# A change to a kernel

A Trainium2 kernel in Tile. Each change is traced through the code before it is run; then its result is given, and at the end why.

## The inputs

From the reference program:

~~~python
D_MODEL = 1024
BATCH = 1
SEQ = 512
DEPTH = 1
CTX_LEN = 256
GRID_W = 64
MIX_WIDTH = D_MODEL
FOURIER_WIDTH = MIX_WIDTH // 2
LRU_WIDTH = MIX_WIDTH // 2
FOURIER_HEADS = 8
FOURIER_HEAD_DIM = FOURIER_WIDTH // FOURIER_HEADS
LRU_HEADS = 8
LRU_HEAD_DIM = LRU_WIDTH // LRU_HEADS
IN_WIDTH = FOURIER_WIDTH + 2 * LRU_WIDTH
CONV_W = 4
LRU_C = 8.0
PEER_HEADS = 8
PEER_NKEYS = 128
PEER_EXPERTS = PEER_NKEYS * PEER_NKEYS
PEER_KEY_HALF = 128
PEER_TOPK = 16
PEER_CHUNK = 128
N_MOD = 6
EPS = 1e-6
kernel_name = 'hybrid_fnet_rglru_peer_block'
_drawn_inputs = setup_inputs
def setup_inputs(seed: int = 0) -> dict:
    key = jax.random.key(seed)
    ks = jax.random.split(key, 24)
    D = D_MODEL
    def nrm(k, shape, scale):
        return jax.random.normal(k, shape, jnp.float32) * scale
    u = jax.random.uniform(ks[14], (DEPTH, 2, LRU_WIDTH), jnp.float32, minval=0.9, maxval=0.999)
    a0 = u ** (1.0 / LRU_C)
    return {
        'x': nrm(ks[0], (BATCH, SEQ, D), 1.0),
        'c': nrm(ks[1], (BATCH, D), 1.0),
        'ctx': nrm(ks[2], (BATCH, CTX_LEN, D), 1.0),
        'c_ctx': nrm(ks[3], (D,), 1.0),
        'w_mod': nrm(ks[4], (DEPTH, D, N_MOD * D), 0.5 * D ** -0.5),
        'b_mod': nrm(ks[5], (DEPTH, N_MOD * D), 0.02),
        'norm1_g': 1.0 + nrm(ks[6], (DEPTH, D), 0.02),
        'w_in': nrm(ks[7], (DEPTH, D, IN_WIDTH), D ** -0.5),
        'conv_w': nrm(ks[8], (DEPTH, CONV_W, LRU_WIDTH), CONV_W ** -0.5),
        'conv_b': nrm(ks[9], (DEPTH, LRU_WIDTH), 0.02),
        'lru_w_a': nrm(ks[10], (DEPTH, 2, LRU_HEADS, LRU_HEAD_DIM, LRU_HEAD_DIM), LRU_HEAD_DIM ** -0.5),
        'lru_b_a': nrm(ks[11], (DEPTH, 2, LRU_WIDTH), 0.02),
        'lru_w_x': nrm(ks[12], (DEPTH, 2, LRU_HEADS, LRU_HEAD_DIM, LRU_HEAD_DIM), LRU_HEAD_DIM ** -0.5),
        'lru_b_x': nrm(ks[13], (DEPTH, 2, LRU_WIDTH), 0.02),
        'lru_lambda': jnp.log(a0) - jnp.log1p(-a0),
        'fourier_out_g': 1.0 + nrm(ks[15], (DEPTH, FOURIER_WIDTH), 0.02),
        'lru_out_g': 1.0 + nrm(ks[16], (DEPTH, LRU_WIDTH), 0.02),
        'w_out': nrm(ks[17], (DEPTH, MIX_WIDTH, D), MIX_WIDTH ** -0.5),
        'norm2_g': 1.0 + nrm(ks[18], (DEPTH, D), 0.02),
        'peer_w_q': nrm(ks[19], (DEPTH, D, PEER_HEADS * 2 * PEER_KEY_HALF), D ** -0.5),
        'peer_sub_keys': nrm(ks[20], (DEPTH, PEER_HEADS, 2, PEER_NKEYS, PEER_KEY_HALF), PEER_KEY_HALF ** -0.5),
        'peer_u': nrm(ks[21], (DEPTH, PEER_EXPERTS, D), D ** -0.5),
        'peer_v': nrm(ks[22], (DEPTH, PEER_EXPERTS, D), PEER_HEADS ** -0.5),
        'final_norm_g': 1.0 + nrm(ks[23], (D,), 0.02),
    }
def setup_inputs(seed=0):
    import zlib
    import numpy as np
    out = dict(_drawn_inputs(seed))
    spreads = {}
    factors = {'ctx': 3.404,
     'norm1_g': 7.05,
     'conv_b': 7.899,
     'lru_b_a': 27.992,
     'lru_b_x': 24.215,
     'fourier_out_g': 22.073,
     'lru_out_g': 53.708,
     'norm2_g': 28.134,
     'final_norm_g': 25.378}
    for name, (base, spread) in spreads.items():
        noise = np.random.default_rng([zlib.crc32(name.encode()), seed]).standard_normal(out[name].shape)
        drawn = base * np.exp(spread * noise) if base else spread * noise
        out[name] = __import__('jax').numpy.asarray(drawn.astype(out[name].dtype))
    for name, factor in factors.items():
        out[name] = (out[name] * factor).astype(out[name].dtype)
    return out
~~~

## The kernel

This version passes the check below. Parts that the changes do not touch are left out, as marked.

~~~python
from contextlib import ExitStack
import numpy as np
import concourse.bass as bass
import concourse.tile as tile
from concourse import mybir
F32 = mybir.dt.float32
F32R = mybir.dt.float32r
F16 = mybir.dt.float16
U32 = mybir.dt.uint32
I32 = mybir.dt.int32
AF = mybir.ActivationFunctionType
ALU = mybir.AluOpType
P = 128
T = 512
C = 256
L = C + T
ND = 8
NB = 4
# ... lines 19 to 22 left out
NCAND = 50
TC = 16
TG = 96
TD = T - TG
NCH = TD // TC
NSP = 4
NV0 = 2
JG = 8
NG = P // JG
V_BMOD, V_N1, V_N2, V_FN, V_CW, V_CB, V_BA, V_BX, V_LAM, V_FG, V_LG = (
    0, 48, 56, 64, 72, 88, 92, 100, 108, 116, 120)
NV = 124
NBUF = 35
NACT = 20
NW = 8
def build(tc, xT, ctxT, c2, c2t, vecs, wm, wsh_d, wu, wf, wg, wgate, wo, wq, keys, u, v, urow, vrow,
          dft, c64, alt, sel, eye, out, dbg=None):
    nc = tc.nc
    dbg = dbg or {}
    V, S, G, PE = nc.vector, nc.scalar, nc.gpsimd, nc.tensor
    es = ExitStack()
    cpool = es.enter_context(tc.tile_pool(name="const", bufs=1))
    xpool = es.enter_context(tc.tile_pool(name="xres", bufs=1))
    raws = es.enter_context(tc.tile_pool(name="raw", bufs=2))
    wspl = es.enter_context(tc.tile_pool(name="wsplit", bufs=2))
    psum = es.enter_context(tc.tile_pool(name="psum", bufs=1, space=bass.MemoryType.PSUM))
    dpool = es.enter_context(tc.tile_pool(name="dram", bufs=1, space=bass.MemoryType.DRAM))
    def act(o, i, f, bias=None, scale=None):
        kw = {}
        if bias is not None:
            kw["bias"] = bias
        if scale is not None:
            kw["scale"] = scale
        return S.activation(o, i, f, **kw)
    def after(ins, prev, why):
        if prev is not None:
            tc.add_manual_dep(ins, prev.name,
                              mybir.DependencyInfo(mybir.DependencyClass.NoSync,
                                                   mybir.DependencyReason.DATA), reason=why)
    last = [None]
    def traced():
        return nc.cur_bb.bb.instructions
    def in_order(first, engines):
        ins = traced()
        k = next(n for n in reversed(range(len(ins))) if ins[n] is first)
        prev = {}
        for i in list(ins[k:]):
# ... lines 70 to 75 stand in the diff
        last[0] = ins
    def pst(tag="ps", n=512, dt=F32):
        return psum.tile([P, n], dt, tag=tag, name="ps_" + tag, bufs={"ps": 5, "pm": 1, "pa": 2}[tag])
    def load(ap, st=""):
        t = raws.tile([P, 2048], F32, tag="raw" + st, name="raw")
        nc.sync.dma_start(t, ap)
        return t
    lo_ins = [None]
    def split(dst, src, lo_eng=None):
        act(dst[0], src, AF.Copy)
        lo_ins[0] = (lo_eng or V).tensor_tensor(dst[1], src, dst[0].bitcast(F32), op=ALU.subtract).ins
        return dst
    def split_w(raw, h, lo_eng=None, st=""):
        return split((wspl.tile([P, 1024], F32R, tag="whi" + st, name="whi"),
                      wspl.tile([P, 1024], F32R, tag="wlo" + st, name="wlo")),
                     raw[:, h * 1024:(h + 1) * 1024], lo_eng)
    def mm3(ps, a, b, start, stop):
        PE.matmul(ps, a[0], b[0], start=start, stop=False)
        PE.matmul(ps, a[0], b[1], start=False, stop=False)
        PE.matmul(ps, a[1], b[0], start=False, stop=stop)
    def cut(pair, sl):
        return pair[0][:, sl], pair[1][:, sl]
    vec = cpool.tile([P, NV], F32, name="vec")
    first_load = nc.sync.dma_start(vec, vecs).ins
    ones = cpool.tile([P, P], F32, name="ones")
    V.memset(ones, 1.0)
    epst = cpool.tile([P, 1], F32, name="epst")
    V.memset(epst, EPS)
    mods = cpool.tile([P, 48], F32, name="mods")
    modc = cpool.tile([P, 16], F32, name="modc")
    def rsqrt(r, m, ss, n):
        tact(r, ss, AF.Abs_reciprocal_sqrt, bias=epst, scale=1.0 / n)
        V.tensor_scalar(m, ss, 1.0 / n, EPS, op0=ALU.mult, op1=ALU.add)
        V.scalar_tensor_tensor(m, m, -0.5, r, op0=ALU.mult, op1=ALU.mult)
        V.tensor_tensor(m, m, r, op=ALU.mult)
        V.scalar_tensor_tensor(r, m, 1.5, r, op0=ALU.add, op1=ALU.mult)
    x2 = [xpool.tile([P, T], F32, name=f"x{d}") for d in range(ND)]
    p1 = ExitStack()
    bp = p1.enter_context(tc.tile_pool(name="b", bufs=NBUF))
    p1c = p1.enter_context(tc.tile_pool(name="p1c", bufs=1))
    def bt(dt=F32, n=L):
        return bp.tile([P, n], dt, tag="b", name="b")
    def bt2(n):
        return bt(F32R, n), bt(F32R, n)
    cc = cpool.tile([P, ND, 2], F32, name="cc")
    nc.sync.dma_start(cc, c2t)
    sil = [p1c.tile([P, 1024], F32, name="sil"), p1c.tile([P, 1024], F32, tag="t4k", name="t4k")]
    for z in range(2):
        nc.sync.dma_start(sil[z], bass.AP(tensor=c2.tensor, offset=c2.offset + z * 1024, ap=[[0, P], [1, 1024]]))
    i2 = cpool.tile([2, 2], F32, name="i2")
    nc.sync.dma_start(i2, eye[0:2, 0:2])
    xn = [bt() for d in range(ND)]
    wsc = {}
    def load_sc(w):
        if w < 2:
            t = load(wm[w], "U")
            wsc[2 * w], wsc[2 * w + 1] = t[:, :1024], t[:, 1024:]
        else:
            for b, tag in enumerate(("whiU", "wloU")):
# ... lines 135 to 159 stand in the diff
    for z in range(2):
        for q in range(2):
            sg = bt(F32, 512)
            o = sil[z][:, q * 512:(q + 1) * 512]
            tact(sg, o, AF.Sigmoid)
            V.tensor_tensor(o, o, sg, op=ALU.mult)
# ... lines 166 to 211 stand in the diff
    shv = shT.rearrange("p (d z) -> p z d", z=2)
    hx = []
    def shift_mm(n, ds):
        for d in ds:
            PE.matmul(shp[n][:2], cc[:, d, :], wsh[d, n], start=(d == 0), stop=(d == ND - 1))
        if d == ND - 1:
            act(shr[n][:2], shp[n][:2], AF.Copy)
    def shift_cols(n):
        for d in range(4 * n, 4 * n + 4):
            PE.matmul(shT[:, 2 * d:2 * d + 2], shr[n][:2, d % 4 * P:(d % 4 + 1) * P], i2, start=True, stop=True)
# ... lines 222 to 227 stand in the diff
        hx.append(split(bt2(L), xn[d]))
        if "hx" in dbg:
            nc.sync.dma_start(dbg["hx"][d], xn[d])
    pss0 = [(pst(), pst()) for h in range(2)]
    def u_mm(pss, wps, d):
        for h in range(2):
# ... lines 234 to 241 stand in the diff
    u_mm(pss0, wpu, 0)
    shift_mm(1, range(4, ND))
    u_mm(pss0, wpu, 1)
    shift_cols(1)
    for d in range(4, ND):
# ... lines 247 to 281 stand in the diff
        for j in range(4):
            cw = vec[:, V_CW + 4 * j + k:V_CW + 4 * j + k + 1]
            cb = vec[:, V_CB + k:V_CB + k + 1]
            if j == 0:
                V.tensor_scalar(yc, pc[:, 0:C], cw, cb, op0=ALU.mult, op1=ALU.add)
                V.tensor_scalar(yx, px[:, :, 0:64], cw, cb, op0=ALU.mult, op1=ALU.add)
            else:
                V.scalar_tensor_tensor(yc, pc[:, j:j + C], cw, yc, op0=ALU.mult, op1=ALU.add)
# ... lines 290 to 338 stand in the diff
                    V.tensor_tensor_scan(r, a, xi, 0.0, op0=ALU.mult, op1=ALU.add)
                    hsum.append(r)
# ... lines 341 to 409 stand in the diff
            ps = pst()
            for t4 in range(4):
                a = cut(fs[t4], slice(k * P, (k + 1) * P))
                mm3(ps[:, :256], a, cut(dsb[s], slice(t4 * 256, (t4 + 1) * 256)), t4 == 0, t4 == 3)
            if s == 0:
                for t4 in range(4):
                    a = cut(fs[t4], slice(k * P, (k + 1) * P))
# ... lines 417 to 424 stand in the diff
        act(bs, pB[:, :256], AF.Copy)
        Y = bt(F32, 512)
# ... lines 427 to 470 stand in the diff
            nc.sync.dma_start(out[d], x2[d])
        es.close()
        return
    hp = es.enter_context(tc.tile_pool(name="h2", bufs=1))
    ap_ = es.enter_context(tc.tile_pool(name="acts", bufs=3))
    pt0 = ExitStack()
    tp = pt0.enter_context(tc.tile_pool(name="tmp", bufs=4))
    A2 = hp.tile([P, ND], F32, name="A2")
    V.tensor_scalar(A2, mods[:, 32:40], 1.0, None, op0=ALU.add)
    V.tensor_tensor(A2, A2, vec[:, V_N2:V_N2 + 8], op=ALU.mult)
    eyeR = hp.tile([P, P], F32R, name="eyeR")
    G.dma_start(eyeR, eye)
    def tmp():
        return tp.tile([P, T], F32, tag="sq", name="sq")
    def rms1024(tmp, sl, n):
        ss = pst("pa")
        for d in range(ND):
            sq = tmp()
            act(sq[:, :n], x2[d][:, sl], AF.Square)
            PE.matmul(ss[:, :n], ones, sq[:, :n], start=(d == 0), stop=(d == ND - 1))
        r = tmp()
        m = tmp()
        rsqrt(r[:, :n], m[:, :n], ss[:, :n], 1024)
        return r[:, :n]
    r = rms1024(tmp, slice(0, T), T)
    h2 = []
    for d in range(ND):
        xn = tmp()
        V.tensor_tensor(xn, x2[d], r, op=ALU.mult)
        act(xn, xn, AF.Identity, bias=mods[:, 24 + d:25 + d], scale=A2[:, d:d + 1])
        h2.append(split((hp.tile([P, T], F32R, name=f"h2h{d}"), hp.tile([P, T], F32R, name=f"h2l{d}")), xn))
        if "h2" in dbg:
            nc.sync.dma_start(dbg["h2"][d], xn)
    pt0.close()
    gx = tc.tile_pool(name="gx", bufs=1)
    gxp = es.enter_context(gx)
    eidx = gxp.tile([P, P], I32, name="eidx")
    gw = gxp.tile([P, P], F32, name="gw")
    dots = gxp.tile([P, P], F32, name="dots")
    pt = ExitStack()
    tpool = pt.enter_context(tc.tile_pool(name="tok", bufs=1))
    pq = ExitStack()
    qp = pq.enter_context(tc.tile_pool(name="q", bufs=2))
    def transposed(n):
        return tpool.tile([P, T], F16, name=n)
    posT, i1T, i2T, ghT, glT = (transposed(n) for n in ("posT", "i1T", "i2T", "ghT", "glT"))
    M = qp.tile([P, 4, 2, 8, 16], F32, name="M", bufs=1)
    I = qp.tile([P, 4, 2, 8, 16], U32, name="I", bufs=1)
    SC = qp.tile([P, 4, 8, 16], F32, name="SC", bufs=1)
    PO = qp.tile([P, 4, 8, 16], U32, name="PO", bufs=1)
    def top16(src, n, vals, idx):
        V.max(vals[:, 0:8], src)
        V.max_index(idx[:, 0:8], vals[:, 0:8], src)
        rest = qp.tile([P, n], F32, tag=f"rest{n}", name="rest")
        V.match_replace(rest, vals[:, 0:8], src, -3.4e38)
        V.max(vals[:, 8:16], rest)
        V.max_index(idx[:, 8:16], vals[:, 8:16], rest)
    for h in range(8):
        raw = load(wq[h])
        kraw = qp.tile([P, 256], F32, tag="kraw", name="kraw")
        nc.sync.dma_start(kraw, keys[h])
        kp = split((qp.tile([P, 256], F32R, tag="khi", name="khi"),
                    qp.tile([P, 256], F32R, tag="klo", name="klo")), kraw, G)
        for p in range(2):
            wp = split_w(raw, p, G)
            ps = pst()
            for d in range(ND):
                mm3(ps, cut(wp, slice(d * P, (d + 1) * P)), h2[d], d == 0, d == ND - 1)
            qT = split((qp.tile([P, T], F32R, tag="qhi", name="qhi"),
                        qp.tile([P, T], F32R, tag="qlo", name="qlo")), ps)
            ps = pst()
            for t4 in range(4):
                sl = slice(t4 * P, (t4 + 1) * P)
                mm3(ps[:, sl], cut(qT, sl), cut(kp, slice(p * P, (p + 1) * P)), True, True)
            sc = qp.tile([P, T], F32, tag="sc", name="sc")
            act(sc, ps, AF.Copy)
            for t4 in range(4):
                top16(sc[:, t4 * P:(t4 + 1) * P], P, M[:, t4, p, h], I[:, t4, p, h])
# ... lines 549 to 551 left out
        for a in range(8):
            n = ROWLEN[a]
            V.tensor_tensor(cand[:, :, START[a]:START[a] + n], s2[:, :, 0:n],
                            s1[:, :, a:a + 1].to_broadcast([P, 4, n]), op=ALU.add)
        V.tensor_tensor(cand[:, :, 42:50], s1[:, :, 8:16], s2[:, :, 0:1].to_broadcast([P, 4, 8]), op=ALU.add)
        for t4 in range(4):
            top16(cand[:, t4], NCAND, SC[:, t4, h], PO[:, t4, h])
# ... lines 559 to 561 left out
    V.tensor_tensor(EX, SCv, SCv[:, :, 0:1].to_broadcast([P, 32, 16]), op=ALU.subtract)
    act(EX, EX, AF.Exp)
    V.tensor_reduce(Z, EX, axis=mybir.AxisListType.X, op=ALU.add)
    V.reciprocal(Z, Z)
# ... lines 566 to 570 left out
    V.tensor_tensor(GL, EXv, GH, op=ALU.subtract)
# ... lines 572 to 579 left out
    r1T = qp.tile([P, T], F16, name="r1T", bufs=1)
    r2T = qp.tile([P, T], F16, name="r2T", bufs=1)
    for dst, src in ((posT, lambda a: PH[:, a]), (r1T, lambda a: IH[:, a, 0]), (r2T, lambda a: IH[:, a, 1]),
                     (ghT, lambda a: GH[:, a]), (glT, lambda a: GL[:, a])):
        ps = pst()
        for a in range(4):
            PE.matmul(ps[:, a * P:(a + 1) * P], src(a), ident, start=True, stop=True)
        act(dst, ps, AF.Copy)
    def gather_idx(dst, rT, base, terms, cond, op):
        acc = pst("pm")
        n = len(terms)
        for k, (c, thr) in enumerate(terms):
            if c is None:
                PE.matmul(acc, selt[:, base + k], rT, start=(k == 0), stop=(k == n - 1))
                continue
            ps = pst()
            PE.matmul(ps, selt[:, base + k], rT, start=True, stop=True)
            t = qp.tile([P, T], F16, tag="lk", name="lk")
            V.scalar_tensor_tensor(t, cond, float(thr), ps, op0=op, op1=ALU.mult)
            PE.matmul(acc, ident, t, start=(k == 0), stop=(k == n - 1))
        act(dst, acc, AF.Copy)
    gather_idx(i1T, r1T, 0, [(None, 0)] + [(1, START[a]) for a in range(1, 16)], posT, ALU.is_ge)
    bT = qp.tile([P, T], F16, name="bT", bufs=1)
    V.tensor_scalar(bT, posT, 40.0, None, op0=ALU.subtract)
    V.scalar_tensor_tensor(bT, posT, 42.0, bT, op0=ALU.is_ge, op1=ALU.mult)
    V.tensor_tensor(bT, posT, bT, op=ALU.subtract)
    for a in range(1, 8):
        m = qp.tile([P, T], F16, tag="lk", name="lk")
        V.tensor_scalar(m, posT, float(START[a]), float(ROWLEN[a - 1]), op0=ALU.is_ge, op1=ALU.mult)
        V.tensor_tensor(bT, bT, m, op=ALU.subtract)
    gather_idx(i2T, r2T, 16, [(1, b) for b in range(16)], bT, ALU.is_equal)
    ps = pst()
    PE.matmul(ps[:, 0:P], i1T[:, 0:P], ident, start=True, stop=True)
    PE.matmul(ps[:, P:2 * P], i2T[:, 0:P], ident, start=True, stop=True)
    e2 = qp.tile([P, P], F32, name="e2", bufs=1)
    act(e2, ps[:, P:2 * P], AF.Copy)
    V.scalar_tensor_tensor(eidx, ps[:, 0:P], 128.0, e2, op0=ALU.mult, op1=ALU.add)
    pq.close()
    po = ExitStack()
    op_ = po.enter_context(tc.tile_pool(name="oh", bufs=2))
    iof = raws.tile([P, P, TC], F32, tag="raw", name="iof")
    G.iota(iof, pattern=[[1, P], [0, TC]], base=0, channel_multiplier=0, allow_small_or_imprecise_dtypes=True)
# ... lines 622 to 624 left out
    for ch in range(NCH):
        sl = slice(TG + ch * TC, TG + (ch + 1) * TC)
        def row(t):
            return t[:, sl][:, None, :].to_broadcast([P, P, TC])
        X0 = op_.tile([P, P, TC], F16, tag="X0", name="X0")
        Y0 = op_.tile([P, P, TC], F16, tag="Y0", name="Y0", bufs=1)
        Y1 = op_.tile([P, P, TC], F16, tag="Y1", name="Y1")
        Y2 = op_.tile([P, P, TC], F16, tag="Y2", name="Y2")
        V.tensor_tensor(X0, io, row(i1T), op=ALU.is_equal)
        V.tensor_tensor(Y0, io, row(i2T), op=ALU.is_equal)
        V.tensor_tensor(Y1, Y0, row(ghT), op=ALU.mult)
        V.tensor_tensor(Y2, Y0, row(glT), op=ALU.mult)
        stg = op_.tile([P, P, TC], F32, tag="stg", name="stg")
        for q in range(TC // 4):
            ps = pst()
            for t in range(4):
                o = ps[:, t * P:(t + 1) * P]
                PE.matmul(o, X0[:, :, 4 * q + t], Y1[:, :, 4 * q + t], start=True, stop=False)
                PE.matmul(o, X0[:, :, 4 * q + t], Y2[:, :, 4 * q + t], start=False, stop=True)
            act(stg[:, :, 4 * q:4 * q + 4], ps.rearrange("p (t j) -> p j t", t=4), AF.Copy, scale=1.0 / GSC)
# ... lines 645 to 647 left out
    def phase_a(g, lo_eng=None, extra=None):
        at = []
        for w in range(JG // 2):
            raw = load(u[g * (JG // 2) + w], "U")
            for h in range(2):
                wp = split_w(raw, h, lo_eng, "U")
                ps = pst("pa")
                for d in range(ND):
                    mm3(ps[:, :TD], cut(wp, slice(d * P, (d + 1) * P)), cut(h2[d], slice(TG, T)),
                        d == 0, d == ND - 1)
                if w % 2 == 0 and h == 0:
                    at.append(act_tile())
                act(at[-1][:, (2 * w + h) % 4], ps[:, :TD], AF.Gelu_apprx_tanh)
                if extra:
                    extra()
        return at
    Ad = dpool.tile([NSP, 2, P, JG // 2 * TD], F32, name="Ad")
    for g in range(NSP):
        for z, at in enumerate(phase_a(g, G)):
            nc.sync.dma_start(Ad[g, z], at.rearrange("p j t -> p (j t)"))
    po.close()
    pt.close()
    wpool = es.enter_context(tc.tile_pool(name="wts", bufs=NW))
    gpool = es.enter_context(tc.tile_pool(name="gts", bufs=2))
    rp = es.enter_context(tc.tile_pool(name="rows", bufs=3))
    def phase_v(g, at):
        gt = gpool.tile([P, NCH, JG, TC], F32, tag="gt", name="gt")
        nc.sync.dma_start(gt, Gd[g].rearrange("p c (j t) -> p c j t", j=JG))
        ws = []
        for j in range(JG):
            a = at[j // 4][:, j % 4]
            av = a.rearrange("p (c t) -> p c t", t=TC)
            V.tensor_tensor(av, av, gt[:, :, j], op=ALU.mult)
            ws.append(split((wpool.tile([P, TD], F32R, tag="wh", name="wh"),
                             wpool.tile([P, TD], F32R, tag="wl", name="wl")), a))
        for w in range(4):
            raw = load(v[4 * g + w])
            for h in range(2):
                d = 2 * w + h
                wp = split_w(raw, h)
                ps = pst()
                for j in range(JG):
                    mm3(ps[:, :TD], cut(wp, slice(j * P, (j + 1) * P)), ws[j], j == 0, j == JG - 1)
                xd = x2[d][:, TG:]
                V.scalar_tensor_tensor(xd, ps[:, :TD], mods[:, 40 + d:41 + d], xd, op0=ALU.mult, op1=ALU.add)
# ... lines 693 to 696 left out
    for z in range(2):
        ps = pst()
        for k in range(4):
            d = 4 * z + k
            o = ps[:, k * P:(k + 1) * P]
            PE.matmul(o, h2[d][0][:, 0:P], eyeR, start=True, stop=False)
            PE.matmul(o, h2[d][1][:, 0:P], eyeR, start=False, stop=True)
        act(hrow[:, z * 512:(z + 1) * 512], ps, AF.Copy)
# ... lines 705 to 707 left out
    def fetch(tab, s):
        t = rp.tile([P, 1024], F32, tag="row", name="row")
        G.indirect_dma_start(out=t[:TG], out_offset=None, in_=tab,
                                   in_offset=bass.IndirectOffsetOnAxis(ap=eidx[:TG, s:s + 1], axis=0))
        return t[:TG]
    def row_u(s):
        t = fetch(urow, s)
        ins = V.scalar_tensor_tensor(t, t, 1.0, hrow[:TG], op0=ALU.mult, op1=ALU.mult,
                                     accum_out=dots[:TG, s:s + 1])
        after(ins.ins, pace[0], "rows spread over the groups")
    def row_w(h):
        dv = dots[:TG, 16 * h:16 * h + 16]
        act(dv, dv, AF.Gelu_apprx_tanh)
        gv = gw[:TG, 16 * h:16 * h + 16]
        V.scalar_tensor_tensor(gv, gv, 1.0 / GSC, dv, op0=ALU.mult, op1=ALU.mult)
    def row_v(s):
        t = fetch(vrow, s)
        o = oacc[:TG]
        if s == 0:
            ins = V.tensor_scalar(o, t, gw[:TG, s:s + 1], None, op0=ALU.mult)
        else:
            ins = V.scalar_tensor_tensor(o, t, gw[:TG, s:s + 1], o, op0=ALU.mult, op1=ALU.add)
        after(ins.ins, pace[0], "rows spread over the groups")
# ... lines 731 to 738 left out
    def finish(sl, n):
        r = rms1024(tmp2, sl, n)
        for d in range(ND):
            o = tmp2()
            V.scalar_tensor_tensor(o[:, :n], x2[d][:, sl], vec[:, V_FN + d:V_FN + d + 1], r,
                                   op0=ALU.mult, op1=ALU.mult)
            nc.sync.dma_start(out[d][:, sl], o[:, :n])
    def rows_done():
        oh = rp.tile([P, 1024], F32R, tag="row", name="row")
        ol = rp.tile([P, 1024], F32R, tag="row", name="row")
        split((oh, ol), oacc)
        for d in range(ND):
            ps = pst()
            PE.matmul(ps[:, :TG], oh[:, d * P:(d + 1) * P], eyeR[:, :TG], start=True, stop=False)
            PE.matmul(ps[:, :TG], ol[:, d * P:(d + 1) * P], eyeR[:, :TG], start=False, stop=True)
            xd = x2[d][:, :TG]
            V.scalar_tensor_tensor(xd, ps[:, :TG], mods[:, 40 + d:41 + d], xd, op0=ALU.mult, op1=ALU.add)
        finish(slice(0, TG), TG)
# ... lines 757 to 769 left out
    for g in range(NSP):
        at = [act_tile() for z in range(2)]
        for z in range(2):
            nc.sync.dma_start(at[z].rearrange("p j t -> p (j t)"), Ad[g, z])
        if g == NSP - 1:
            pend = phase_a(NSP, None, some_rows)
        phase_v(g, at)
# ... lines 777 to 780 left out
    finish(slice(TG, T), TD)
# ... lines 782 to 787 left out
def hilo(c):
    hi = r12(c.astype(np.float32))
    return hi, r12((c - hi.astype(np.float64)).astype(np.float32))
def prep(i):
# ... lines 792 to 804 left out
    st = lambda m: m.reshape(ND, P, 2, 2, P).transpose(2, 1, 3, 0, 4).reshape(2, P, 2048)
# ... lines 806 to 808 left out
    gt = np.zeros((P, 2, 2, 2, 2, P), np.float32)
# ... lines 810 to 863 left out
~~~

## The check

Each version is built for the chip and then run in the instruction-level simulator with its race detector on. The run must end, and the outputs must be finite and agree with the reference within bounds. A version can fail by a data race, a semaphore race, a deadlock, NaN or inf, wrong values, a read of memory that it has not written, or a refusal by the build. The simulator fills memory that was never written with NaN and refuses most reads of bytes that still belong to an earlier tile. Tile gives a tile its slot at its first write; tiles of one tag take their slots in the order in which the code first writes them, while other ready work may be reordered; a deadlock over slots is found when the kernel is built. The race detector takes semaphore waits and drains, with what follows from them, as order. Queue order serves between TensorE's matmuls and transposes, except in the row-tile case below; on another engine it does not order a compute instruction's write after an earlier compute instruction's read, whatever the distance. It also counts as data races, when nothing orders them, two engines on one PSUM bank and 32-partition quadrant, reads included; two matmuls from different row tiles of one tiling mode into one bank and quadrant; and two Pool instructions in which different Q7 cores both read or both write the same 16 partitions, the cores being counted from each operand's start partition. A wait on an engine's compute instruction covers its earlier compute instructions. Most reads of SBUF or PSUM bytes last written under another tensor's name are refused, padding included.

## Change 1, to the kernel above

~~~diff
--- before.py
+++ after.py
@@ -70,6 +70,14 @@
             if i.engine in engines:
                 after(i, prev.get(i.engine), "program order")
                 prev[i.engine] = i
+        return ins[-1], prev
+    def hold_back(mark, engines):
+        at, prev = mark
+        ins = traced()
+        k = next(n for n in reversed(range(len(ins))) if ins[n] is at)
+        for i in list(ins[k + 1:]):
+            if i.engine in engines and i.engine in prev:
+                after(i, prev[i.engine], "program order")
     def tact(*a, **kw):
         ins = act(*a, **kw).ins
         after(ins, last[0], "activation table order")
@@ -135,25 +143,43 @@
                 t = wsc[2 * w + b] = wspl.tile([P, 1024], F32, tag=tag, name=tag)
                 nc.sync.dma_start(t, wm[w, :, b * 1024:(b + 1) * 1024])
     wsh = {}
-    def load_sh(n):
-        for d in range(ND):
+    def load_sh(n, ds):
+        for d in ds:
             wsh[d, n] = bt(F32, 512)
             nc.sync.dma_start(wsh[d, n], wsh_d[d, n])
     load_sc(0)
+    load_sc(1)
     for d in range(ND):
         nc.sync.dma_start(x2[d], xT[d])
-    load_sc(1)
+    load_sc(2)
+    load_sc(3)
+    load_sh(0, range(4))
     for d in range(ND):
         nc.sync.dma_start(xn[d][:, :C], ctxT[d])
-    load_sc(2)
-    load_sc(3)
+    load_sh(0, range(4, ND))
     rawu = {0: load(wu[0])}
-    load_sh(0)
-    load_sh(1)
+    load_sh(1, range(ND))
     rawu[1] = load(wu[1], "U")
     graw = load(wgate)
     in_order(first_load, (nc.sync.engine,))
     start = traced()[-1]
+    lam = vec[:, V_LAM:V_LAM + 8]
+    sp, e_, s_, q_, z8, n8 = (cpool.tile([P, 8], F32, name=n) for n in ("sp", "e_", "s_", "q_", "z8", "n8"))
+    tact(e_, lam, AF.Abs)
+    tact(e_, e_, AF.Exp, scale=-1.0)
+    V.tensor_scalar(s_, e_, 2.0, None, op0=ALU.add)
+    V.reciprocal(s_, s_)
+    V.tensor_tensor(s_, s_, e_, op=ALU.mult)
+    V.tensor_tensor(q_, s_, s_, op=ALU.mult)
+    V.memset(sp, 1.0 / 17)
+    for n in (15, 13, 11, 9, 7, 5, 3, 1):
+        V.tensor_tensor(sp, sp, q_, op=ALU.mult)
+        V.tensor_scalar(sp, sp, 1.0 / n, None, op0=ALU.add)
+    V.tensor_tensor(sp, sp, s_, op=ALU.mult)
+    V.tensor_scalar(e_, lam, -1.0, 0.0, op0=ALU.mult, op1=ALU.max)
+    V.scalar_tensor_tensor(sp, sp, 2.0, e_, op0=ALU.mult, op1=ALU.add)
+    V.tensor_scalar(z8, sp, 8.0, None, op0=ALU.mult)
+    V.tensor_scalar(n8, sp, -8.0, None, op0=ALU.mult)
     sg = cpool.tile([P, ND, 2], F32, name="sg")
     tact(sg, cc, AF.Sigmoid)
     V.tensor_tensor(cc, cc, sg, op=ALU.mult)
@@ -166,46 +192,12 @@
     def mod_dot(dst, wt, z):
         junk = p1c.tile([P, 1024], mybir.dt.bfloat16, tag="junk", name="junk")
         return V.scalar_tensor_tensor(junk, wt, 1.0, sil[z], op0=ALU.mult, op1=ALU.mult, accum_out=dst).ins
-    def mod_dot2(dst, wt):
-        pr = p1c.tile([P, 1024], F32, tag="t4k", name="t4k")
-        ins = G.tensor_tensor(pr, wt, sil[0], op=ALU.mult).ins
-        S.activation(pr, pr, AF.Copy, accum_out=dst)
-        return ins
     def mod_bias(a, b):
         V.tensor_tensor(mods[:, a:b], mods[:, a:b], vec[:, V_BMOD + a:V_BMOD + b], op=ALU.add)
     def sc_dots(w):
         for k in (2 * w, 2 * w + 1):
             for z, dst in enumerate((mods, modc)):
                 mod_dot(dst[:, 8 + k:9 + k], wsc[k], z)
-    sc_dots(0)
-    ssx = pst()
-    ssc = pst()
-    for d in range(ND):
-        sq = bt()
-        act(sq[:, C:], x2[d], AF.Square)
-        PE.matmul(ssx, ones, sq[:, C:], start=(d == 0), stop=(d == ND - 1))
-    for d in range(ND):
-        sq = bt()
-        act(sq[:, :C], xn[d][:, :C], AF.Square)
-        PE.matmul(ssc[:, :C], ones, sq[:, :C], start=(d == 0), stop=(d == ND - 1))
-    sc_dots(1)
-    sc_dots(2)
-    rstd = bt()
-    m = bt()
-    rsqrt(rstd[:, C:], m[:, C:], ssx, 1024)
-    rsqrt(rstd[:, :C], m[:, :C], ssc[:, :C], 1024)
-    def norm1(d, eng):
-        eng.tensor_tensor(xn[d][:, C:], x2[d], rstd[:, C:], op=ALU.mult)
-        eng.tensor_tensor(xn[d][:, :C], xn[d][:, :C], rstd[:, :C], op=ALU.mult)
-    for d in range(4):
-        norm1(d, V)
-        norm1(4 + d, G)
-    sc_dots(3)
-    A1 = cpool.tile([P, 2, ND], F32, name="A1")
-    for z, mm in enumerate((mods, modc)):
-        V.tensor_tensor(mm[:, 8:16], mm[:, 8:16], vec[:, V_BMOD + 8:V_BMOD + 16], op=ALU.add)
-        V.scalar_tensor_tensor(A1[:, z], mm[:, 8:16], 1.0, vec[:, V_N1:V_N1 + 8], op0=ALU.add, op1=ALU.mult)
-    wpu = [split_w(rawu[0], h) for h in range(2)]
     shp = [pst("pa"), pst("pa")]
     shr = [bt(F32, 512), bt(F32, 512)]
     shT = pst("pm", 16)
@@ -222,6 +214,40 @@
         sl = slice(4 * n, 4 * n + 4)
         for z, mm in enumerate((mods, modc)):
             V.tensor_tensor(mm[:, sl], shv[:, z, sl], vec[:, V_BMOD + 4 * n:V_BMOD + 4 * n + 4], op=ALU.add)
+    rstd = bt()
+    m = bt()
+    def mean_squares(src, sl, n):
+        ss = pst()
+        for d in range(ND):
+            sq = bt()
+            act(sq[:, :n], src[d], AF.Square)
+            PE.matmul(ss[:, :n], ones, sq[:, :n], start=(d == 0), stop=(d == ND - 1))
+        return ss[:, :n]
+    def norm1(eng, d, src, sl):
+        eng.tensor_tensor(xn[d][:, sl], src, rstd[:, sl], op=ALU.mult)
+    sx, sc = slice(C, L), slice(0, C)
+    sc_dots(0)
+    sc_dots(1)
+    ssx = mean_squares(x2, sx, T)
+    sc_dots(2)
+    rsqrt(rstd[:, sx], m[:, sx], ssx, 1024)
+    shift_mm(0, range(4))
+    for d in range(4):
+        norm1(V, d, x2[d], sx)
+        norm1(G, 4 + d, x2[4 + d], sx)
+    ssc = mean_squares([xn[d][:, sc] for d in range(ND)], sc, C)
+    shift_mm(0, range(4, ND))
+    sc_dots(3)
+    A1 = cpool.tile([P, 2, ND], F32, name="A1")
+    for z, mm in enumerate((mods, modc)):
+        V.tensor_tensor(mm[:, 8:16], mm[:, 8:16], vec[:, V_BMOD + 8:V_BMOD + 16], op=ALU.add)
+        V.scalar_tensor_tensor(A1[:, z], mm[:, 8:16], 1.0, vec[:, V_N1:V_N1 + 8], op0=ALU.add, op1=ALU.mult)
+    rsqrt(rstd[:, sc], m[:, sc], ssc, 1024)
+    for d in range(4):
+        norm1(V, d, xn[d][:, sc], sc)
+        norm1(G, 4 + d, xn[4 + d][:, sc], sc)
+    shift_cols(0)
+    wpu = [split_w(rawu[0], h, (V, G)[h]) for h in range(2)]
     def make_hx(d):
         act(xn[d][:, :C], xn[d][:, :C], AF.Identity, bias=modc[:, d:d + 1], scale=A1[:, 1, d:d + 1])
         act(xn[d][:, C:], xn[d][:, C:], AF.Identity, bias=mods[:, d:d + 1], scale=A1[:, 0, d:d + 1])
@@ -234,8 +260,6 @@
             a = cut(wps[h], slice(d * P, (d + 1) * P))
             mm3(pss[h][0][:, :C], a, cut(hx[d], slice(0, C)), d == 0, d == ND - 1)
             mm3(pss[h][1], a, cut(hx[d], slice(C, L)), d == 0, d == ND - 1)
-    shift_mm(0, range(ND))
-    shift_cols(0)
     shift_mm(1, range(4))
     for d in range(4):
         make_hx(d)
@@ -247,35 +271,22 @@
         make_hx(d)
     for d in range(2, ND):
         u_mm(pss0, wpu, d)
-    in_order(start, (PE.engine, S.engine, V.engine))
-    lam = vec[:, V_LAM:V_LAM + 8]
-    sp, e_, s_, q_, z8, n8 = (cpool.tile([P, 8], F32, name=n) for n in ("sp", "e_", "s_", "q_", "z8", "n8"))
-    act(e_, lam, AF.Abs)
-    tact(e_, e_, AF.Exp, scale=-1.0)
-    V.tensor_scalar(s_, e_, 2.0, None, op0=ALU.add)
-    V.reciprocal(s_, s_)
-    V.tensor_tensor(s_, s_, e_, op=ALU.mult)
-    V.tensor_tensor(q_, s_, s_, op=ALU.mult)
-    V.memset(sp, 1.0 / 17)
-    for n in (15, 13, 11, 9, 7, 5, 3, 1):
-        V.tensor_tensor(sp, sp, q_, op=ALU.mult)
-        V.tensor_scalar(sp, sp, 1.0 / n, None, op0=ALU.add)
-    V.tensor_tensor(sp, sp, s_, op=ALU.mult)
-    V.tensor_scalar(e_, lam, -1.0, 0.0, op0=ALU.mult, op1=ALU.max)
-    V.scalar_tensor_tensor(sp, sp, 2.0, e_, op0=ALU.mult, op1=ALU.add)
-    V.tensor_scalar(z8, sp, 8.0, None, op0=ALU.mult)
-    V.tensor_scalar(n8, sp, -8.0, None, op0=ALU.mult)
+    wpu1 = [split_w(rawu[1], h, V, "U") for h in range(2)]
+    opened = in_order(start, (PE.engine, S.engine, V.engine))
     pads = []
     for n in range(2):
         pad = p1c.tile([P, 259 + 8 * 67], F32, name=f"pad{n}")
         G.memset(pad, 0.0)
         pads.append(pad)
-    def conv(k, psc, psx):
+    def u_evac(k, psc, psx):
+        pad = pads[k % 2]
+        act(pad[:, 2:258], psc[:, :C], AF.Copy)
+        act(pad[:, 259:].rearrange("p (r w) -> p r w", r=8)[:, :, 2:66],
+            psx.rearrange("p (r w) -> p r w", r=8), AF.Copy)
+    def conv(k):
         pad = pads[k % 2]
         pc = pad[:, :259]
         px = pad[:, 259:].rearrange("p (r w) -> p r w", r=8)
-        act(pc[:, 2:258], psc[:, :C], AF.Copy)
-        act(px[:, :, 2:66], psx.rearrange("p (r w) -> p r w", r=8), AF.Copy)
         y = bt()
         yc = y[:, :C]
         yx = y[:, C:].rearrange("p (r w) -> p r w", r=8)
@@ -290,49 +301,48 @@
                 V.scalar_tensor_tensor(yx, px[:, :, j:j + 64], cw, yx, op0=ALU.mult, op1=ALU.add)
         if "y" in dbg:
             nc.sync.dma_start(dbg["y"][k], y)
-        return y
+        ys[k] = (y, bt2(L))
+    def y_split(k):
+        split(ys[k][1], ys[k][0])
     ys = {}
-    def u_out(w, pss):
-        for h in range(2):
-            y = conv(2 * w + h, *pss[h])
-            ys[2 * w + h] = (y, split(bt2(L), y))
     hsum = []
-    lru_end = [None]
-    def lru(w):
-        gp = split_w(graw, w)
-        rr, xx, aa = {}, {}, {}
-        for h in range(2):
-            k = 2 * w + h
-            y, yp = ys[k]
+    rr, xx = {}, {}
+    gp = {}
+    def gates(k):
+        w, h = k // 2, k % 2
+        y, yp = ys[k]
+        for dr in range(2):
+            gt = []
+            for g in range(2):
+                o = ((dr * 2 + g) * 2 + h) * P
+                a = cut(gp[w], slice(o, o + P))
+                psc = pst()
+                psx = pst()
+                mm3(psc[:, :C], a, cut(yp, slice(0, C)), True, True)
+                mm3(psx, a, cut(yp, slice(C, L)), True, True)
+                r = bt()
+                o = (V_BA if g == 0 else V_BX) + 4 * dr + k
+                tact(r[:, :C], psc[:, :C], AF.Sigmoid, bias=vec[:, o:o + 1])
+                tact(r[:, C:], psx, AF.Sigmoid, bias=vec[:, o:o + 1])
+                gt.append(r)
+            G.tensor_tensor(gt[1], gt[1], y, op=ALU.mult)
+            rr[k, dr], xx[k, dr] = gt
+    aa = {}
+    def decays(ks):
+        for k in ks:
             for dr in range(2):
-                gt = []
-                for g in range(2):
-                    o = ((dr * 2 + g) * 2 + h) * P
-                    a = cut(gp, slice(o, o + P))
-                    psc = pst()
-                    psx = pst()
-                    mm3(psc[:, :C], a, cut(yp, slice(0, C)), True, True)
-                    mm3(psx, a, cut(yp, slice(C, L)), True, True)
-                    r = bt()
-                    o = (V_BA if g == 0 else V_BX) + 4 * dr + k
-                    tact(r[:, :C], psc[:, :C], AF.Sigmoid, bias=vec[:, o:o + 1])
-                    tact(r[:, C:], psx, AF.Sigmoid, bias=vec[:, o:o + 1])
-                    gt.append(r)
-                G.tensor_tensor(gt[1], gt[1], y, op=ALU.mult)
-                rr[h, dr], xx[h, dr] = gt
-        for h in range(2):
-            for dr in range(2):
-                o = 4 * dr + 2 * w + h
-                r = rr[h, dr]
-                a = aa[h, dr] = bt()
+                o = 4 * dr + k
+                r = rr[k, dr]
+                a = aa[k, dr] = bt()
                 tact(a, r, AF.Exp, scale=n8[:, o:o + 1])
                 tact(r, r, AF.Tanh, scale=z8[:, o:o + 1])
                 a2 = bt()
                 G.tensor_tensor(a2, a, a, op=ALU.mult)
                 V.scalar_tensor_tensor(r, a2, 1.0, r, op0=ALU.add, op1=ALU.mult)
-        for h in range(2):
+    def scans(ks):
+        for k in ks:
             for dr in range(2):
-                r, xi, a = rr[h, dr], xx[h, dr], aa[h, dr]
+                r, xi, a = rr[k, dr], xx[k, dr], aa[k, dr]
                 tact(r, r, AF.Sqrt)
                 V.tensor_tensor(xi, xi, r, op=ALU.mult)
                 if dr == 0:
@@ -341,69 +351,116 @@
                 else:
                     V.tensor_tensor_scan(r[:, C - 1::-1], a[:, C - 1::-1], xi[:, C - 1::-1], 0.0,
                                          op0=ALU.mult, op1=ALU.add)
-                    lru_end[0] = V.tensor_tensor_scan(
-                        r[:, L - 1:C - 1:-1], a[:, L - 1:C - 1:-1], xi[:, L - 1:C - 1:-1],
-                        r[:, 0:1], op0=ALU.mult, op1=ALU.add).ins
+                    V.tensor_tensor_scan(r[:, L - 1:C - 1:-1], a[:, L - 1:C - 1:-1], xi[:, L - 1:C - 1:-1],
+                                         r[:, 0:1], op0=ALU.mult, op1=ALU.add)
                     G.tensor_tensor(hsum[-1][:, C:], hsum[-1][:, C:], r[:, C:], op=ALU.add)
-    def gate_branch(w):
-        raw = load(wg[w], "U")
-        for h in range(2):
-            wp = split_w(raw, h, V, "U")
-            ps = pst("pa")
-            for d in range(ND):
-                mm3(ps, cut(wp, slice(d * P, (d + 1) * P)), cut(hx[d], slice(C, L)), d == 0, d == ND - 1)
-            t = bt(F32, 512)
-            act(t, ps, AF.Copy)
-            gel.append(t)
-    gel = []
-    start = traced()[-1]
-    wpu1 = [split_w(rawu[1], h, V, "U") for h in range(2)]
-    u_out(0, pss0)
-    pss1 = [(pst(), pst()) for h in range(2)]
-    for d in range(ND):
-        u_mm(pss1, wpu1, d)
-    u_out(1, pss1)
-    lru(0)
-    gate_branch(0)
-    lru(1)
-    gate_branch(1)
-    in_order(start, (PE.engine,))
-    fps = [pst() for _ in range(4)]
-    for w in range(2):
-        raw = load(wf[w])
-        for h in range(2):
-            wp = split_w(raw, h, V)
-            for e in range(2):
-                d = 4 * w + 2 * h + e
-                b = cut(wp, slice(e * 512, (e + 1) * 512))
-                for t4 in range(4):
-                    mm3(fps[t4], cut(hx[d], slice(C + t4 * P, C + (t4 + 1) * P)), b, d == 0, d == ND - 1)
-    fs = [split(bt2(512), fps[t4]) for t4 in range(4)]
-    ssr = pst("pa")
-    for k in range(NB):
-        tact(gel[k], gel[k], AF.Gelu_apprx_tanh)
-        rx = hsum[k][:, C:]
-        V.tensor_tensor(rx, rx, gel[k], op=ALU.mult)
-        if "rx" in dbg:
-            nc.sync.dma_start(dbg["rx"][k], rx)
-        sq = bt(F32, 512)
-        act(sq, rx, AF.Square)
-        PE.matmul(ssr, ones, sq, start=(k == 0), stop=(k == NB - 1))
-    def norm_split(src, r, gcol):
-        V.scalar_tensor_tensor(src, src, vec[:, gcol:gcol + 1], r, op0=ALU.mult, op1=ALU.mult)
-        return split(bt2(512), src)
-    r = bt(F32, 512)
-    rsqrt(r, bt(F32, 512), ssr, 512)
-    mr = [norm_split(hsum[k][:, C:], r, V_LG + k) for k in range(NB)]
-    raw = load(dft)
-    dsb = [split_w(raw, s, G) for s in range(2)]
     c64_sb = p1c.tile([P, 2, 2, P], F32R, name="c64_sb")
     G.dma_start(c64_sb, c64)
     alt_sb = p1c.tile([P, 2], F32R, name="alt_sb")
     G.dma_start(alt_sb, alt)
+    gel = []
+    rawg = {}
+    wpg = {}
+    def gate_weights(k):
+        w, h = k // 2, k % 2
+        if h == 0:
+            rawg[0] = load(wg[w], "U")
+        wpg[k] = split_w(rawg[0], h, V, "U")
+    def gate_branch(k):
+        ps = pst("pa")
+        for d in range(ND):
+            mm3(ps, cut(wpg[k], slice(d * P, (d + 1) * P)), cut(hx[d], slice(C, L)), d == 0, d == ND - 1)
+        t = sil[1][:, k * 512:(k + 1) * 512] if k < 2 else bt(F32, 512)
+        act(t, ps, AF.Copy)
+        gel.append(t)
+    def u_block(k):
+        pss = (pst(), pst())
+        for d in range(ND):
+            a = cut(wpu1[k % 2], slice(d * P, (d + 1) * P))
+            mm3(pss[0][:, :C], a, cut(hx[d], slice(0, C)), d == 0, d == ND - 1)
+            mm3(pss[1], a, cut(hx[d], slice(C, L)), d == 0, d == ND - 1)
+        u_evac(k, *pss)
+    rawm = {}
+    def mod_col(k, st="U"):
+        w, b = k // 2, k % 2
+        if b == 0:
+            rawm[0] = load(wm[4 + w], st)
+        mod_dot(mods[:, 16 + k:17 + k], rawm[0][:, b * 1024:(b + 1) * 1024], 0)
+    def mod_cols(w, st=""):
+        mod_col(2 * w, st)
+        mod_col(2 * w + 1, st)
+    start = traced()[-1]
+    u_evac(0, *pss0[0])
+    u_evac(1, *pss0[1])
+    gp[0] = split_w(graw, 0)
+    conv(0)
+    y_split(0)
+    u_block(2)
+    gate_weights(0)
+    conv(1)
+    gates(0)
+    y_split(1)
+    conv(2)
+    mod_cols(0)
+    u_block(3)
+    gate_weights(1)
+    gates(1)
+    y_split(2)
+    conv(3)
+    mod_cols(1)
+    gate_branch(0)
+    gate_weights(2)
+    y_split(3)
+    decays([0, 1])
+    gate_branch(1)
+    gate_weights(3)
+    gp[1] = split_w(graw, 1)
+    scans([0, 1])
+    mod_cols(2)
+    gate_branch(2)
+    gates(2)
+    gates(3)
+    mod_cols(3)
+    fps = [pst() for _ in range(4)]
+    rawf = [load(wf[w]) for w in range(2)]
+    def f_weights(k):
+        return split_w(rawf[k // 2], k % 2)
+    def f_mm(k, wp):
+        for e in range(2):
+            d = 2 * k + e
+            b = cut(wp, slice(e * 512, (e + 1) * 512))
+            for t4 in range(4):
+                mm3(fps[t4], cut(hx[d], slice(C + t4 * P, C + (t4 + 1) * P)), b, d == 0, d == ND - 1)
+    f0 = f_weights(0)
+    f1 = f_weights(1)
+    mod_cols(4, "U")
+    mod_cols(5, "U")
+    decays([2])
+    gate_branch(3)
+    f_mm(0, f0)
+    f0 = f_weights(2)
+    decays([3])
+    f_mm(1, f1)
+    mod_cols(6, "U")
+    f1 = f_weights(3)
+    scans([2])
+    f_mm(2, f0)
+    f_mm(3, f1)
+    raw = load(dft, "U")
+    dsb = [split_w(raw, s, V, "U") for s in range(2)]
+    rawo = [load(wo[w]) for w in range(2)]
+    def out_weights(k):
+        wp = split_w(rawo[k // 2], k % 2, V, ("", "U")[k // 2 % 2])
+        if k % 2 and k < 4:
+            rawo.append(load(wo[2 + k // 2]))
+        return wp
+    fs = [split(bt2(512), fps[t4]) for t4 in range(4)]
+    scans([3])
+    wpo = {k: out_weights(k) for k in range(2)}
+    mod_bias(16, 24)
     Ys = []
     ssf = pst("pm")
-    for k in range(NB):
+    def dft_seq(k):
         ab = []
         for s in range(2):
             n = 258 - 2 * s
@@ -417,8 +474,10 @@
                     PE.matmul(ps[:, 256:258], a[0], alt_sb, start=(t4 == 0), stop=False)
                     PE.matmul(ps[:, 256:258], a[1], alt_sb, start=False, stop=(t4 == 3))
             ab.append(split(bt2(n), ps[:, :n]))
-        pA = pst()
-        pB = pst()
+        return ab
+    def dft_head(k, ab):
+        pA = pst("pa")
+        pB = pst("pa")
         mm3(pA[:, :258], (c64_sb[:, 0, 0], c64_sb[:, 0, 1]), ab[0], True, True)
         mm3(pB[:, :256], (c64_sb[:, 1, 0], c64_sb[:, 1, 1]), ab[1], True, True)
         bs = bt(F32, 256)
@@ -427,44 +486,90 @@
         act(Y[:, 256:257], pA[:, 256:257], AF.Copy)
         V.tensor_tensor(Y[:, 0:256], pA[:, 0:256], bs, op=ALU.subtract)
         V.tensor_tensor(Y[:, 511:256:-1], pA[:, 1:256], bs[:, 1:256], op=ALU.add)
-        sq = bt(F32, 512)
-        act(sq, Y, AF.Square)
-        PE.matmul(ssf, ones, sq, start=(k == 0), stop=(k == NB - 1))
-        Ys.append(Y)
         if "fm" in dbg:
             nc.sync.dma_start(dbg["fm"][k], Y)
-    for w in range(16):
-        t = load(wm[4 + w], "U")
-        for b in range(2):
-            k = 16 + 2 * w + b
-            wt = t[:, b * 1024:(b + 1) * 1024]
-            if w < 12:
-                after(mod_dot(mods[:, k:k + 1], wt, 0), lru_end[0], "order")
+        return Y
+    def scaled_split(src, col):
+        hi, lo = bt2(512)
+        act(hi, src, AF.Copy, scale=col)
+        V.scalar_tensor_tensor(lo, src, col, hi.bitcast(F32), op0=ALU.mult, op1=ALU.subtract)
+        return hi, lo
+    def dft_out(k, Y):
+        Ys.append(scaled_split(Y, vec[:, V_FG + k:V_FG + k + 1]))
+    def dft_sum(k, Y):
+        act(Y, Y, AF.Square)
+        PE.matmul(ssf, ones, Y, start=(k == 0), stop=(k == NB - 1))
+    def rec_out(k):
+        rx = hsum[k][:, C:]
+        V.tensor_tensor(rx, rx, gel[k], op=ALU.mult)
+        if "rx" in dbg:
+            nc.sync.dma_start(dbg["rx"][k], rx)
+        sq = bt(F32, 512)
+        act(sq, rx, AF.Square)
+        PE.matmul(ssr, ones, sq, start=(k == 0), stop=(k == NB - 1))
+    for k in range(NB):
+        tact(gel[k], gel[k], AF.Gelu_apprx_tanh)
+    ab0 = dft_seq(0)
+    ab1 = dft_seq(1)
+    ssr = pst("ps")
+    for k in range(NB):
+        rec_out(k)
+    Y0 = dft_head(0, ab0)
+    mod_col(14)
+    ab0 = dft_seq(2)
+    mod_col(15)
+    Y1 = dft_head(1, ab1)
+    dft_out(0, Y0)
+    ab1 = dft_seq(3)
+    mod_col(16)
+    Y2 = dft_head(2, ab0)
+    dft_out(1, Y1)
+    mod_col(17)
+    Y3 = dft_head(3, ab1)
+    dft_out(2, Y2)
+    dft_sum(0, Y0)
+    dft_out(3, Y3)
+    wpo[2] = out_weights(2)
+    wpo[3] = out_weights(3)
+    dft_sum(1, Y1)
+    dft_sum(2, Y2)
+    dft_sum(3, Y3)
+    r = bt(F32, 512)
+    rsqrt(r, bt(F32, 512), ssr, 512)
+    rF = bt(F32, 512)
+    rsqrt(rF, bt(F32, 512), ssf, 512)
+    mr = []
+    def rec_norm(k):
+        rx = hsum[k][:, C:]
+        G.tensor_tensor(rx, rx, r, op=ALU.mult)
+        mr.append(scaled_split(rx, vec[:, V_LG + k:V_LG + k + 1]))
+    def out_proj(k, wp, ms, r=None):
+        for e in range(2):
+            d = 2 * (k % 4) + e
+            ps = pst("ps")
+            for c in range(NB):
+                o = (e * 4 + c) * P
+                mm3(ps, cut(wp, slice(o, o + P)), ms[c], c == 0, c == NB - 1)
+            if r is None:
+                V.scalar_tensor_tensor(x2[d], ps, mods[:, 16 + d:17 + d], x2[d], op0=ALU.mult, op1=ALU.add)
             else:
-                mod_dot2(mods[:, k:k + 1], wt)
-        if w == 3:
-            mod_bias(16, 24)
+                t = bt(F32, 512)
+                V.scalar_tensor_tensor(t, ps, mods[:, 16 + d:17 + d], r, op0=ALU.mult, op1=ALU.mult)
+                G.tensor_tensor(x2[d], x2[d], t, op=ALU.add)
+    for k in range(8):
+        out_proj(k, wpo[k], *((Ys, rF) if k < 4 else (mr,)))
+        if k + 4 < 8:
+            wpo[k + 4] = out_weights(k + 4)
+        if k < 4:
+            rec_norm(k)
+        if k < 7:
+            mod_cols(9 + k, "U")
     mod_bias(24, 48)
-    def out_proj(half, ms):
-        for w in range(2):
-            raw = load(wo[2 * half + w])
-            for h in range(2):
-                wp = split_w(raw, h, G)
-                for e in range(2):
-                    d = 4 * w + 2 * h + e
-                    ps = pst("pa")
-                    for k in range(NB):
-                        o = (e * 4 + k) * P
-                        mm3(ps, cut(wp, slice(o, o + P)), ms[k], k == 0, k == NB - 1)
-                    V.scalar_tensor_tensor(x2[d], ps, mods[:, 16 + d:17 + d], x2[d],
-                                           op0=ALU.mult, op1=ALU.add)
-    out_proj(1, mr)
-    r = bt(F32, 512)
-    rsqrt(r, bt(F32, 512), ssf, 512)
-    out_proj(0, [norm_split(Ys[k], r, V_FG + k) for k in range(NB)])
+    in_order(start, (PE.engine, S.engine, V.engine))
     if "x2" in dbg:
         for d in range(ND):
             nc.sync.dma_start(dbg["x2"][d], x2[d])
+    hold_back(opened, (S.engine, V.engine, PE.engine))
     p1.close()
     if "stop1" in dbg:
         for d in range(ND):
~~~

### Trace

1. Hunks in order.
- `in_order` returns `(ins[-1], prev)`; new `hold_back` adds NoSync edges.
- Loads: `load_sh(n, ds)`, sync DMA order changed, softplus block moved up.
- `mod_dot2` removed. The norm-1 opening is rewritten (`mean_squares`, `norm1`, `shift_mm` in parts): tags `b`, `ps`, `pa`, `pm`.
- `wpu` lo half 1 goes to Pool; `wpu1` is split earlier.
- `conv` is divided into `u_evac`, `conv`, `y_split`; `lru` into `gates`, `decays`, `scans`. `gel[0:2]` now live in `sil[1]`.
- Modulation columns are spread over the code, tags `raw`/`rawU`. Weights use `whi/wlo` and `whiU/wloU`.
- DFT is split into `dft_seq`, `dft_head`, `dft_out`, `dft_sum`; `ssr` moves to `ps`. The Fourier RMS factor `rF` is applied after the projection.
- PE, ScalarE and VectorE are held in program order over the whole phase.

2. First DMA chain. Can the sync order close on itself? `rawU` has 2 slots: wm[0], wm[1], then `rawu[1]`, which needs `sc_dots(0)` finished. That needs `sil` (loaded earlier) and `sg` tiles of tag `b`, first written after `load_sh(1, range(ND))`. Those DMAs stand ahead of `rawu[1]`. `b` holds 8 `xn` + 16 `wsh` = 24 of 35. wm[2] and wm[3] take two slots each of `whiU` and `wloU`. `graw` takes the second `raw` slot. No cycle.

3. Opening, tag `b`. 24, plus `rstd`, `m`, one or more `sq`: 27 at the least need. `shift_mm(0, range(4))` leaves `d` = 3, so `if d == ND - 1` stays false; the second call ends at 7 and copies to `shr[0]`. By then the eight `wsh[d, 0]` are read. `make_hx` for 0..3 adds 8 after `wsh[0..3, 1]` are read: 8 + 4 + 8. After all of `make_hx`: 16 `hx`. The bank of `shp[0]` stays open between its parts, and other matmuls go to other tags' banks, so no other `start=True` clears its bits. `ssx` and `ssc` are read before `pss0` needs four of five `ps` slots.

4. Are all bytes of `xn` written? DMA fills `[:C]`; `norm1(.., x2[d], sx)` writes `[C:]`, and 4..7 go to Pool. The `ssc` squares trace before the in-place `norm1` on `sc`, and Tile tracks the WAR. All operands are SBUF, legal for Pool.

5. Main question: with three engines in program order, does any tag need more slots than are live there? Tag `b`:
- hx 16; conv(0) 17; y_split(0) 19; conv(1) 20; gates(0) 24, then y0 and its pair go: 21.
- y_split(1) 23; conv(2) 24; gates(1) 28, then 25.
- y_split(2) 27; conv(3) 28; y_split(3) 30. `gate_branch(0)` uses `sil[1]`, adding nothing.
- decays([0, 1]): four `a` and one transient `a2`: the last trip stands at 34 + 1 = 35. NBUF = 35, an exact fit. Each earlier `a2` is released by an earlier VectorE instruction.
- scans([0, 1]) free four `a`, four `xi`, two `r`: 24. gate_branch(2) 25; gates(2) 29, then 26; gates(3) 30, then 27.
- decays([2]) peaks at 30, leaves 29; gate_branch(3) 30; f_mm(0) frees 4 hx: 26; decays([3]) peaks at 29, leaves 28; f_mm(1) frees 4 hx: 24; scans([2]) leaves 19.
- f_mm(2) and f_mm(3) free the last 8 hx: 11; `fs` 19; scans([3]) 14; two `ab` sets 22. Up to `dft_sum(3, Y3)` the tail holds at most Ys 8, Y 4, hsum 4, fs 8, ab 8, two gel and a transient: 35. In fact `gel` are freed in `rec_out` and `ab0`/`ab1` are consumed before later Ys exist.
The count closes without a shortage.

6. Split weights. U: `wpu1[0]` ends in u_block(2), then gate_weights(0); `wpu1[1]` ends in u_block(3), then gate_weights(1); gate_branch(0) precedes gate_weights(2), gate_branch(1) precedes gate_weights(3). `dsb` follows gate_branch(2) and (3). `wpo[2]`, `wpo[3]` follow dft_seq(3). Plain: gp[0] is last read in gates(1), before gp[1] is written; f0 and f1 come after gates(3); f_weights(2) follows f_mm(0), f_weights(3) follows f_mm(1); wpo[0:2] follow f_mm(3). wpo[4..7], of which 6 and 7 take U, each follow out_proj(0..3). Closed.

7. Raw tiles. `graw` keeps one plain slot to gp[1]; wm[4] and wm[5] pass through the other in turn. `rawf` takes both after mod_cols(3), read before `rawo`. `out_weights(1)` loads wo[2] once `rawo[0]` is read, and `out_weights(3)` loads wo[3]. U: rawg w=0 spans gate_weights(0) to (1), while mod_cols(0), (1) use plain. dft, then wm[11], wm[12] follow. No tag exceeds two.

8. PSUM. gates take 2 `ps` at a time. `fps` takes 4, and until `fs` only `pa` is used besides. `ssr` holds one while dft_seq(2), (3) use one more; `pA`, `pB` fill `pa` and are read before the next head. `ssf` takes `pm` after `shT`. Separate tiles have separate banks, and same-bank accesses by two engines are serialized within a tensor. Closed.

9. Pads. u_evac(2) writes pad0 after conv(0); u_evac(3) writes pad1 after conv(1). The borders from `G.memset` stay untouched.

10. `sil[1]` as `gel`: does a later reader need the silu values? `mod_dot` with z=1 occurs only in `sc_dots`, all earlier; `mod_col` passes 0. `mod_dot2`, which reused tag `t4k` (one slot), is gone, so nothing waits for `sil[1]` to be released.

11. Modulation: mod_cols 0..6, mod_col 14..17, then mod_cols 9..15 for k = 0..6: w = 0..15, columns 16..47, each once. `mod_bias(16, 24)` follows columns 0..7 of that range; `mod_bias(24, 48)` follows the last.

12. Values. Row factors `rF` lie along tokens (free axis), and the projection contracts partitions, so `(ps * mods) * rF` equals the earlier order. k<4 pairs wo[0], wo[1] with `Ys`; k>=4 pairs wo[2], wo[3] with `mr`, as before. `dft_sum` squares `Y` in place after `dft_out` has read it for each k. rec_norm(0..3) fills `mr` before out_proj(4). x2 additions on Pool then VectorE are tracked.

13. `scaled_split`: `act(hi, src, AF.Copy, scale=col)` is a Copy with a [P,1] scale. Is it legal? The Trainium skill's ScalarE page gives `func(scale * in + bias)` with scale as an immediate or [128,1] pointer, though the activation-table page notes special operand handling for Copy without details. No printed line uses Copy with a pointer scale. On the stated formula, hi is the rounded product and `lo = src*col - hi`, one fp32 product: consistent. VectorE reads SBUF only, all from partition 0.

14. `hold_back` draws edges only to instructions traced earlier, `prev` of the opening; `tact` edges also go backward. No cycle. Apart from `rawu[1]`, which step 2 covers, DMA and Pool work waits only on earlier traced releases. Hidden lines are not guessed at.

15. Nothing found fails. The riskiest access is the fourth transient `a2` in decays([0, 1]), closed by 16 + 8 + 6 + 4 + 1 = 35 = `NBUF = 35`; the Copy with a pointer scale leaves a smaller doubt. A pass is expected.

Verdict before the run: it passes the check (chance of passing: 77 in 100).

### Result

The version passed the check.

## Why change 1 passed

A near version deadlocked:

~~~text
DeadlockException: Deadlock detected!
Tile raw_1655 (needed by I-1656, InstDMACopy from kernel.py::89) is waiting for a slot of tag 'rawU' of pool 'raw' (bufs=2); all of that tag's slots are held by raw_1438, raw_1546.
Tile whi_1307 (needed by I-1309, InstActivation from kernel.py::56) is waiting for a slot of tag 'whiU' of pool 'wsplit' (bufs=2); all of that tag's slots are held by whi_1261, whi_1265.
Tile raw_1315 (needed by I-1316, InstDMACopy from kernel.py::89) is waiting for a slot of tag 'raw' (without tag= or offset=, a tile's tag is its name) of pool 'raw' (bufs=2); all of that tag's slots are held by raw_1271, raw_1305.
[cut]
~~~

From that version to this one:

~~~diff
--- before.py
+++ after.py
@@ -457,5 +457,5 @@
     fs = [split(bt2(512), fps[t4]) for t4 in range(4)]
     scans([3])
-    wpo = {k: out_weights(k) for k in range(4)}
+    wpo = {k: out_weights(k) for k in range(2)}
     mod_bias(16, 24)
     Ys = []
@@ -530,4 +530,6 @@
     dft_sum(0, Y0)
     dft_out(3, Y3)
+    wpo[2] = out_weights(2)
+    wpo[3] = out_weights(3)
     dft_sum(1, Y1)
     dft_sum(2, Y2)
~~~

The tightest new ordering is over tag `whiU`, which has two slots. `dsb = [split_w(raw, s, V, "U") for s in range(2)]` takes both, and `dft_seq(3)` is their last reader. `out_weights(2)` and `out_weights(3)` use "U" too, because `("", "U")[k // 2 % 2]` gives "U" for both. In this version `wpo = {k: out_weights(k) for k in range(2)}` takes only plain slots, and `wpo[2]` and `wpo[3]` are written after `dft_seq(3)`.

The near version had `range(4)` there. The ScalarE copy that first writes `wpo[2]` then needed a `whiU` slot, while `in_order(start, (PE.engine, S.engine, V.engine))` held the later `split` copies of `dft_seq` behind it. The squares in `rec_out` stand behind it too, so TensorE, also in program order, stops at the `ssr` matmul after `dft_seq(1)`, and the last reads of `dsb` in `dft_seq(3)` do not come. This matches `whi_1307`, needed by an InstActivation, with `whi_1261` and `whi_1265` likely being `dsb`.

`raw_1315` is likely the load of `wo[3]`: `raw_1271` and `raw_1305` would be `wo[1]`, which the blocked splits still have to read, and `wo[2]`. `raw_1655` is likely a later modulation load, stalled by held VectorE dots. The slot rule comes from the stated check and the message, the order from the code.

The trace in hindsight. Step 6 decided it: "`wpo[2]`, `wpo[3]` follow dft_seq(3)" is the very order that the near version lacked. Step 15 ranked the 35-tile fit of tag `b` as the riskiest place. That sum recounts correctly, but the near run broke at `whiU`. The result settles step 13's doubt for the build and the simulator, which accept `AF.Copy` with a `[P, 1]` scale; the chip is not run. Step 14 left hidden lines aside, and they brought no fault in this run.

To carry over. When a change holds several engines in program order and moves weight splits ahead of other work, check for each tag that the last reader of the slot being reused does not stand behind the new tile's first write, in a held order or through what it depends on.
